# A change to a kernel

A Trainium2 kernel in raw Bass. Each change is traced through the code before it is run; then its result is given, and at the end why.

## The inputs

From the reference program:

~~~python
D_MODEL = 1024
BATCH = 1
SEQ = 1024
DEPTH = 1
DEC_BATCH = 8
DEC_SEQ = 8
PAST_LEN = 1024
PAGE_SIZE = 128
N_HEADS = 16
HEAD_DIM = 64
N_KV_HEADS = 4
GQA_GROUP = N_HEADS // N_KV_HEADS
WINDOW = 128
ATTN_BLOCK = WINDOW
Q_DIM = N_HEADS * HEAD_DIM
KV_DIM = N_KV_HEADS * HEAD_DIM
N_BUCKETS = 32
MAX_EXACT = N_BUCKETS // 2
MAX_DISTANCE = 128
D_CONV = D_MODEL
CONV_WIDTH = 31
N_GROUPS = 4
EXPERTS_PER_GROUP = 8
N_EXPERTS = N_GROUPS * EXPERTS_PER_GROUP
TOP_K = 2
D_EXPERT = 256
MOE_BLOCK = 128
EPS = 1e-6
IN_DIM = 2 * D_CONV + Q_DIM + 2 * KV_DIM + 2 * D_MODEL
SPLITS = [D_CONV, 2 * D_CONV, 2 * D_CONV + Q_DIM, 2 * D_CONV + Q_DIM + KV_DIM,
          2 * D_CONV + Q_DIM + 2 * KV_DIM, 2 * D_CONV + Q_DIM + 2 * KV_DIM + D_MODEL]
kernel_name = "hybrid_conformer_swa_hmoe_step"
_drawn_inputs = setup_inputs
def setup_inputs(seed: int = 0) -> dict:
    key = jax.random.key(seed)
    ks = jax.random.split(key, 28)
    def nrm(k, shape, scale):
        return jax.random.normal(k, shape, jnp.float32) * scale
    return {
        "x_prompt": nrm(ks[0], (BATCH, SEQ, D_MODEL), 1.0),
        "x_sample": nrm(ks[1], (DEC_BATCH, DEC_SEQ, D_MODEL), 1.0),
        "state_conv": nrm(ks[2], (DEC_BATCH, CONV_WIDTH - 1, D_CONV), 0.5),
        "cache_k": nrm(ks[3], (DEC_BATCH, WINDOW, N_KV_HEADS, HEAD_DIM), 1.0),
        "cache_v": nrm(ks[4], (DEC_BATCH, WINDOW, N_KV_HEADS, HEAD_DIM), 1.0),
        "norm_attn_g": 1.0 + nrm(ks[5], (D_MODEL,), 0.05),
        "w_in": nrm(ks[6], (D_MODEL, IN_DIM), D_MODEL ** -0.5),
        "q_norm_g": 1.0 + nrm(ks[7], (HEAD_DIM,), 0.05),
        "k_norm_g": 1.0 + nrm(ks[8], (HEAD_DIM,), 0.05),
        "rel_bias": nrm(ks[9], (N_BUCKETS, N_HEADS), 0.5),
        "attn_sinks": nrm(ks[10], (N_HEADS,), 0.5),
        "w_dw": nrm(ks[11], (CONV_WIDTH, D_CONV), CONV_WIDTH ** -0.5),
        "b_dw": nrm(ks[12], (D_CONV,), 0.02),
        "conv_ln_g": 1.0 + nrm(ks[13], (D_CONV,), 0.05),
        "conv_ln_b": nrm(ks[14], (D_CONV,), 0.02),
        "w_conv_out": nrm(ks[15], (D_CONV, D_MODEL), D_CONV ** -0.5),
        "b_conv_out": nrm(ks[16], (D_MODEL,), 0.02),
        "w_attn_out": nrm(ks[17], (Q_DIM, D_MODEL), Q_DIM ** -0.5),
        "w_out": nrm(ks[18], (D_MODEL, D_MODEL), D_MODEL ** -0.5),
        "norm_ffn_g": 1.0 + nrm(ks[19], (D_MODEL,), 0.05),
        "w_grp": nrm(ks[20], (D_MODEL, N_GROUPS), D_MODEL ** -0.5),
        "b_grp": nrm(ks[21], (N_GROUPS,), 0.01),
        "w_router": nrm(ks[22], (D_MODEL, N_EXPERTS), D_MODEL ** -0.5),
        "b_router": nrm(ks[23], (N_EXPERTS,), 0.01),
        "w_gate": nrm(ks[24], (N_EXPERTS, D_MODEL, D_EXPERT), D_MODEL ** -0.5),
        "w_up": nrm(ks[25], (N_EXPERTS, D_MODEL, D_EXPERT), D_MODEL ** -0.5),
        "w_down": nrm(ks[26], (N_EXPERTS, D_EXPERT, D_MODEL), D_EXPERT ** -0.5),
    }
def setup_inputs(seed=0):
    import zlib
    import numpy as np
    out = dict(_drawn_inputs(seed))
    spreads = {}
    factors = {'q_norm_g': 2.931,
     'attn_sinks': 7.774,
     'conv_ln_b': 3.376,
     'b_grp': 23.667,
     'b_router': 2.704}
    for name, (base, spread) in spreads.items():
        noise = np.random.default_rng([zlib.crc32(name.encode()), seed]).standard_normal(out[name].shape)
        drawn = base * np.exp(spread * noise) if base else spread * noise
        out[name] = jnp.asarray(drawn.astype(out[name].dtype))
    for name, factor in factors.items():
        out[name] = (out[name] * factor).astype(out[name].dtype)
    return out
~~~

## The kernel

This version passes the check below. Parts that the changes do not touch are left out, as marked.

~~~python
from contextlib import ExitStack
import numpy as np
import concourse.bass as bass
from concourse import mybir
F32 = mybir.dt.float32
F16 = mybir.dt.float16
I32 = mybir.dt.int32
U32 = mybir.dt.uint32
ALU = mybir.AluOpType
ACT = mybir.ActivationFunctionType
AX = mybir.AxisListType
ds = bass.ds
P = 128
D = 1024
KC = D // P
SEQ = 1024
NSEQ, DSEQ = 8, 8
T = SEQ + NSEQ * DSEQ
NT = SEQ // P
TT = NT + 1
TP = TT * P
THIRD = 364
TM = 3 * THIRD
TS = NSEQ * DSEQ
HS = TS // 2
SU = 8
HD, NH, NKV = 64, 16, 4
GQ = NH // NKV
KVW = NKV * HD
QKVW = D + 2 * KVW
WIN = 128
SW = WIN + HS
NB = 32
RW = 383
COPIES = 32
TAPS = 31
HIST = TAPS - 1
SLEN = HIST + DSEQ
GLU_W = HIST + SEQ + NSEQ * SLEN
COL_A, COL_B, COL_Q, COL_GA, COL_GB = 0, D, 2 * D, 2 * D + QKVW, 3 * D + QKVW
IN_DIM = 4 * D + QKVW
NG, EPG = 4, 8
# ... lines 43 to 48 stand in the diff
RP = 8 + NE
EPS = 1e-6
NEG = -1.0e30
S_X, S_W, S_H = 64.0, 128.0, 32.0
UNSCALE = 1.0 / (S_X * S_W)
class OnChip:
    pass
def mm3(pe, out, stat, mov, start, stop):
    pe.matmul(out, stat[0], mov[0], start=start, stop=False)
    pe.matmul(out, stat[0], mov[1], start=False, stop=False)
    return pe.matmul(out, stat[1], mov[0], start=False, stop=stop)
def rows_on_partitions(ap, count, width):
    return bass.AP(tensor=ap.tensor, offset=ap.offset, ap=[[0, count], [1, width]])
def high_weights(g):
    return g.big[:, 0:KC * QKVW // 2].bitcast(F16).rearrange("p (k n) -> p k n", k=KC)
def attention_phase(nc, sem, g, A):
    with ExitStack() as c:
        def sb(name, shape, dt):
            return c.enter_context(nc.sbuf_tensor(name, shape, dt))
        def ps(name, shape, dt):
            return c.enter_context(nc.psum_tensor(name, shape, dt))
        w_h, w_l = high_weights(g), g.w_qkv_l
        lent_h, lent_l = (buf[:].rearrange("p k n -> p (k n)").bitcast(F32) for buf in (g.oT_h, g.oT_l))
        x_in = lent_h[:, 0:4 * D].rearrange("p (a n) -> p a n", a=4)
        xg = lent_l[:, 0:2 * D].rearrange("p (a n) -> p a n", a=2)
# ... lines 74 to 122 left out
        w_high, w_low, sum_done, mean_done, rstd_done, xg_done, xT_done, x_high, xT_free = (
            sem("n_" + n) for n in ("w_high", "w_low", "sum", "mean", "rstd", "xg", "xT", "high", "xT_free"))
# ... lines 125 to 201 left out
        def _(pool):
# ... lines 203 to 218 left out
            for i0 in range(0, P, COPIES):
                pool.dma_start(bias[i0:i0 + COPIES],
                               bass.AP(tensor=A["dist_dram"].tensor, offset=P - 1 - i0,
# ... lines 222 to 230 left out
            for b4 in range(4):
                for r in range(GQ):
                    row = (b4 * GQ + r) * DSEQ
                    for own, first, count in ((0, 0, WIN), (1, WIN + b4 * DSEQ, DSEQ)):
                        pool.dma_start(g.s_bias[row:row + DSEQ, :, first:first + count],
                                       bass.AP(tensor=A["dist_dram"].tensor, offset=r * RW + P - 1 + own * WIN,
                                               ap=[[NH * RW - 1, DSEQ], [GQ * RW, NKV], [1, count]])).then_inc(sbias_ld, 16)
                    pool.dma_start(g.s_nsink[row:row + DSEQ, :],
                                   bass.AP(tensor=A["attn_sinks"].tensor, offset=r,
                                           ap=[[0, DSEQ], [GQ, NKV]]),
                                   allow_slow_non_contiguous=True).then_inc(ssnk_ld, 16)
            with pool.Fori(2, TT) as t:
# ... lines 243 to 246 left out
        def _(act):
# ... lines 248 to 255 left out
            def x_turned(t):
                act.wait_ge(xT_done, t + 1)
# ... lines 258 to 274 left out
            def split_qkv(t):
# ... lines 276 to 279 left out
                for half in range(2):
                    r = slice(half * HD, (half + 1) * HD)
# ... lines 282 to 352 left out
            with act.Fori(1, NT - 1) as t:
# ... lines 354 to 357 left out
        def _(dve):
# ... lines 359 to 361 left out
            dve.tensor_tensor(by_dist[:], psP[0:NH, 0:RW], mask[:], ALU.add).then_inc(dist_done, 1)
            def x_scale(t):
                dve.wait_ge(sum_done, t + 1)
                dve.tensor_scalar(x_ms[:, t:t + 1], x_ss[:, t:t + 1], 1.0 / D, EPS, ALU.mult, ALU.add).then_inc(mean_done, 1)
                dve.wait_ge(rstd_done, t + 1)
                dve.scalar_tensor_tensor(xg[:, t % 2], x_in[:, t % 4], x_rstd[:, t:t + 1], x_gain,
# ... lines 368 to 376 left out
            def mean_squares(t):
                dve.wait_ge(sq_done, t + 1)
                dve.tensor_reduce(ss[:], sq[:].rearrange("p (h d) -> p h d", d=HD), AX.X, ALU.add).then_inc(ss_done, 1)
                dve.wait_ge(ss_done, t + 1)
                dve.tensor_scalar(ms[:], ss[:], 1.0 / HD, EPS, ALU.mult, ALU.add).then_inc(ms_done, 1)
# ... lines 382 to 399 left out
            def split_qkv(t):
# ... lines 401 to 404 left out
                for half in range(2):
                    r = slice(half * HD, (half + 1) * HD)
# ... lines 407 to 411 left out
            def logits(t, grp, lo):
                n, s = 4 * t + grp, grp % 2
                dve.wait_ge(s_done, n + 1)
                dve.scalar_tensor_tensor(prob[:, s, :, lo:], psS[:, s, :, lo:], 1.0 / (S_X * S_X * 8.0),
                                         bias[:, grp * GQ:(grp + 1) * GQ, lo:], op0=ALU.mult,
                                         op1=ALU.add).then_inc(s_free, 1)
# ... lines 418 to 425 left out
            def denominator(t, grp):
# ... lines 427 to 429 left out
                dve.tensor_tensor(dent[:, s], den[:, s], esk[:, s], ALU.add).then_inc(dent_done, 1)
# ... lines 431 to 474 left out
            dve.memset(g.oT_h[:, :, T:TP], 0.0).then_inc(setup_done, 1)
            dve.memset(g.oT_l[:, :, T:TP], 0.0).then_inc(setup_done, 1)
# ... lines 477 to 507 left out
            with dve.Fori(1, NT) as t:
# ... lines 509 to 514 left out
        def _(pe):
# ... lines 516 to 519 left out
            def x_turn(t):
# ... lines 521 to 523 left out
                for k in range(KC):
                    last = pe.transpose(psT[:, k, :], xg[:, t % 2, k * P:(k + 1) * P], g.ident[:])
                last.then_inc(xT_done, 1)
            def early_pieces(t, pair):
                pe.wait_ge(w_low, 2 * pair + 2)
                for nb in range(3):
                    cols = slice(nb * 512, (nb + 1) * 512)
# ... lines 531 to 535 left out
            def half_piece(t, nb, half):
                if half == 0:
                    pe.wait_ge(proj_free, 3 * t + nb)
                cols = slice(nb * 512, (nb + 1) * 512)
# ... lines 540 to 653 left out
            with pe.Fori(1, NT - 1) as t:
# ... lines 655 to 661 left out
def conv_phase(nc, sem, g, A):
    with ExitStack() as c:
        def sb(name, shape, dt):
            return c.enter_context(nc.sbuf_tensor(name, shape, dt))
# ... lines 666 to 672 left out
        th = region[:, 2 * GLU_W:2 * GLU_W + TM]
# ... lines 674 to 724 left out
        def sample_oT(buf, r):
            rows = slice((r % 2) * HD, (r % 2 + 1) * HD)
            return buf[rows, :, SEQ:SEQ + TS].rearrange("d (a g e) n -> d a g e n", a=2, e=2)[:, :, :, r // 2]
# ... lines 728 to 760 left out
        def _(sp):
# ... lines 762 to 765 left out
            sp.sem_inc(w_ld, 16 * W32)
            with sp.Fori(W32, NP) as n:
# ... lines 768 to 771 left out
        def _(pool):
            pool.wait_ge(setup, 1)
            with pool.Fori(0, KC) as k:
# ... lines 775 to 791 left out
        def _(act):
# ... lines 793 to 803 left out
            def first_taps(k, p):
                act.wait_ge(glu_done, 2 * k + 1)
                act.wait_ge(even_done, k)
                act.sem_inc(taps_go, 1)
# ... lines 808 to 811 left out
                act.sem_inc(taps_go, 1)
                act.activation(y_odd, glu[:, p, 1:1 + SEQ], ACT.Copy,
                               scale=taps[:, ds(k, 1), 1:2].rearrange("p a b -> p (a b)")).then_inc(odd_done, 1)
            def sample_taps(k, p):
                act.wait_ge(glu_done, 2 * k + 2)
                act.sem_inc(taps_go, 1)
# ... lines 818 to 903 left out
            with act.Fori(1, KC // 2) as u:
# ... lines 905 to 944 left out
        def _(dve):
            dve.memset(glu[:, :, 0:HIST], 0.0).then_inc(setup, 1)
            dve.memset(ones[:], 1.0 / D).then_inc(setup, 1)
            dve.sem_inc(w_low, W32 - 1)
            dve.sem_inc(glu_free, 2)
# ... lines 950 to 954 left out
            def gated(i):
                dve.wait_ge(ex_mm, 2 * i + 2)
                dve.wait_ge(gb_out, i + 1)
                dve.scalar_tensor_tensor(thirds(gate_b[:]), thirds(gate_b[:]), 1.0, psa[:, :, 0:THIRD], op0=ALU.add,
                                         op1=ALU.mult).then_inc(v_out, 1)
            def chunk(k, p):
# ... lines 961 to 963 left out
                dve.scalar_tensor_tensor(glu[:, p, HIST:HIST + SEQ], th[:, 0:SEQ], 1.0, a_s[:, 0:SEQ],
                                         op0=ALU.add, op1=ALU.mult).then_inc(glu_done, 1)
                seqs = glu[:, p, HIST + SEQ:].rearrange("p (b n) -> p b n", b=NSEQ)
                dve.scalar_tensor_tensor(seqs[:, :, HIST:], th[:, SEQ:T].rearrange("p (b i) -> p b i", b=NSEQ), 1.0,
                                         a_s[:, SEQ:T].rearrange("p (b i) -> p b i", b=NSEQ),
                                         op0=ALU.add, op1=ALU.mult).then_inc(glu_done, 1)
            def sample_operands():
                for a in range(2):
                    rows = slice(a * HD, (a + 1) * HD)
                    dve.wait_ge(s_q_high, a + 1)
                    dve.scalar_tensor_tensor(s_qT_l[rows], ps_q[:, a], g.gq64[0:HD, 0:1], s_qT_h[rows],
                                             op0=ALU.mult, op1=ALU.subtract).then_inc(s_q_low, 1)
                dve.wait_ge(s_kn_high, 2)
                for a in range(2):
                    rows = slice(a * HD, (a + 1) * HD)
                    dve.scalar_tensor_tensor(s_kn_l[rows], ps_k[:, a], S_X, s_kn_h[rows],
# ... lines 980 to 989 left out
            def sample_softmax():
                for grp in range(NKV):
                    dve.wait_ge(s_mm, grp + 1)
                    dve.scalar_tensor_tensor(s_p[:, 2 * grp:2 * grp + 2], ps_s[:, grp % 2], 1.0 / (S_X * S_X * 8.0),
                                             g.s_bias[:, grp:grp + 1].to_broadcast([P, 2, SW]),
                                             op0=ALU.mult, op1=ALU.add).then_inc(s_logit, 1)
# ... lines 996 to 1006 left out
                dve.memset(y[:, :, T:TM], 0.0).then_inc(setup, 1)
# ... lines 1008 to 1010 left out
                dve.tensor_tensor(s_st[:, 5], s_st[:, 3], s_st[:, 4], ALU.add).then_inc(s_stat, 1)
# ... lines 1012 to 1036 left out
            def conv(k, p, u, first=False):
                seqs = glu[:, p, HIST + SEQ:].rearrange("p (b n) -> p b n", b=NSEQ)
                y_p = row(y, k)[:, 0:SEQ]
                y_s = row(y, k)[:, SEQ:T]
# ... lines 1041 to 1043 left out
                for j in range(2, TAPS):
# ... lines 1045 to 1048 left out
                    dve.scalar_tensor_tensor(y_j, glu[:, p, j:j + SEQ], tap, y_j, op0=ALU.mult,
                                             op1=ALU.add).then_inc(tap_done, 1)
# ... lines 1051 to 1061 left out
                dve.tensor_reduce(y_s, prods, AX.X, ALU.add).then_inc(tap_done, 1)
                dve.wait_ge(tap_done, NTAP * k + TAPS - 2)
                dve.tensor_tensor(y_p, y_p, y_odd, ALU.add).then_inc(tap_done, 1)
                dve.wait_ge(tap_done, NTAP * k + NTAP)
                dve.sem_inc(glu_free, 1)
# ... lines 1067 to 1083 left out
            with dve.Fori(1, KC // 2) as u:
# ... lines 1085 to 1101 left out
            dve.tensor_scalar(thirds(var), psb[:, :, 0:THIRD], EPS, None, ALU.add).then_inc(v_done, 1)
# ... lines 1103 to 1109 left out
            dve.tensor_scalar(var, var, -0.5, 1.5, ALU.mult, ALU.add).then_inc(r_done, 1)
# ... lines 1111 to 1113 left out
            def swish_low(k):
                dve.wait_ge(zi, k + 1)
                dve.wait_ge(zt, k + 1)
                dve.scalar_tensor_tensor(row(y, k), slot(work, k), 1.0, slot(work2, k), op0=ALU.add,
# ... lines 1118 to 1139 left out
        def _(pe):
            def product(n, pos, out, done, by_col, some=(0, 1, 2)):
                pe.wait_ge(w_low, n + W32)
                for s in some:
                    cols = slice(s * THIRD, (s + 1) * THIRD)
# ... lines 1145 to 1155 left out
            def half(j):
                return slice(HD * (j // 2), HD * (j // 2) + HD)
# ... lines 1158 to 1165 left out
            def sample_scores():
# ... lines 1167 to 1169 left out
                for grp in range(NKV):
                    r, heads = half(grp), slice(32 * (grp % 2), 32 * (grp % 2) + 32)
# ... lines 1172 to 1196 left out
            def sample_values():
# ... lines 1198 to 1200 left out
                for u in range(SU):
                    grp, h = u // 2, u % 2
                    cols = slice(grp * HD, (grp + 1) * HD)
                    for b4 in range(4):
                        rows = slice(32 * b4, 32 * b4 + 32)
                        mm3(pe, ps_o[rows, u], (s_pT_h[:, u, rows], s_pT_l[:, u, rows]),
                            (s_v_h[:, 4 * h + b4, cols], s_v_l[:, 4 * h + b4, cols]), True, False)
                        last = mm3(pe, ps_o[rows, u], (s_pn_h[:, u, rows], s_pn_l[:, u, rows]),
# ... lines 1209 to 1252 left out
            with pe.Fori(1, KC // 2) as u:
# ... lines 1254 to 1283 left out
def merge_phase(nc, sem, g, A):
    with ExitStack() as c:
        def sb(name, shape, dt):
            return c.enter_context(nc.sbuf_tensor(name, shape, dt))
# ... lines 1288 to 1325 left out
        def _(pool):
            by_chunk = A["gates"].rearrange("(i j) p n -> j p i n", i=2)
            with pool.Fori(0, KC) as j:
# ... lines 1329 to 1337 left out
        def _(act):
            act.sem_inc(out_a, 3)
# ... lines 1340 to 1355 left out
            with act.Fori(0, KC - 2) as j:
# ... lines 1357 to 1360 left out
            with act.Fori(KC - 2, KC) as j:
# ... lines 1362 to 1365 left out
        def _(dve):
            dve.memset(g.mT_h[:, :, TM:TP], 0.0).then_inc(lo, 1)
            dve.memset(g.mT_l[:, :, TM:TP], 0.0).then_inc(lo, 1)
            dve.sem_inc(g_used, 2)
            dve.sem_inc(w_low, 2)
            dve.sem_inc(w_free, 2)
# ... lines 1372 to 1380 left out
            def step(j, s):
# ... lines 1382 to 1384 left out
                dve.scalar_tensor_tensor(slot(u, n), gate_cols(j, 0, s), 1.0, slot(conv, n), op0=ALU.add,
                                         op1=ALU.mult).then_inc(u_done, 1)
                dve.wait_ge(u_done, n + 1)
                dve.scalar_tensor_tensor(slot(m, n), gate_cols(j, 1, s), UNSCALE, slot(u, n), op0=ALU.mult,
                                         op1=ALU.add).then_inc(m_done, 1)
# ... lines 1390 to 1392 left out
            def chunk(j):
# ... lines 1394 to 1397 left out
                dve.sem_inc(g_used, 1)
            with dve.Fori(0, KC - 2) as j:
                low(j)
                chunk(j)
            with dve.Fori(KC - 2, KC) as j:
                chunk(j)
        @block.tensor
        def _(pe):
            with pe.Fori(0, KC) as j:
                with pe.Fori(0, 3) as s:
# ... lines 1408 to 1416 left out
                pe.sem_inc(w_free, 1)
def ffn_phase(nc, sem, g, A):
    with ExitStack() as c:
        def sb(name, shape, dt):
            return c.enter_context(nc.sbuf_tensor(name, shape, dt))
        def ps(name, shape, dt):
            return c.enter_context(nc.psum_tensor(name, shape, dt))
        GU = 2 * DE
        HK = KC // 2
        W_GU, W_DN = KC * GU, 2 * D
        wo_h, wo_l = g.wo_h, g.wo_l
        xnT_f = g.xnT[:].rearrange("p a k n -> p (a k n)").bitcast(F32)
        big_f = g.big[:]
        gu32_a = sb("e_gu32", [P, 2, KC, GU], F32)
        d32_a = sb("e_d32", [P, 2, 2, D], F32)
        gu32 = [gu32_a[:, 0], gu32_a[:, 1]] + [s[:, 0:W_GU].rearrange("p (k n) -> p k n", k=KC) for s in (xnT_f, big_f)]
        d32 = [d32_a[:, 0], d32_a[:, 1]] + [s[:, W_GU:W_GU + W_DN].rearrange("p (k n) -> p k n", k=2)
                                            for s in (xnT_f, big_f)]
        gu = sb("e_gu", [P, 2, 2, KC, GU], F16)
        d = sb("e_d", [P, 2, 2, 2, D], F16)
        gu_h, gu_l, d_h, d_l = gu[:, 0], gu[:, 1], d[:, 0], d[:, 1]
        rest = W_GU + W_DN
        xg = xnT_f[:, rest:rest + 2 * D].rearrange("p (a n) -> p a n", a=2)
        th, sg, hid = (xnT_f[:, rest + 2 * D + i * DE:rest + 2 * D + (i + 1) * DE] for i in range(3))
        hT = xnT_f[:, rest + 2 * D + 3 * DE:rest + 2 * D + 4 * DE].bitcast(F16).rearrange("p (a k n) -> p a k n", a=2, k=2)
        hT_h, hT_l = hT[:, 0], hT[:, 1]
# ... lines 1443 to 1448 stand in the diff
        r_l = sb("o_r_l", [P, KC, RP], F16)
        rb = sb("o_rb", [P, RP], F32)
        hn = sb("o_hn", [P, 2, D], F32)
        y_o = hn
        room = sb("o_room", [P, W_GU + W_DN], F32)
        gu32.append(room[:, 0:W_GU].rearrange("p (k n) -> p k n", k=KC))
        d32.append(room[:, W_GU:].rearrange("p (k n) -> p k n", k=2))
        x_in = room[:, 0:3 * D].rearrange("p (a n) -> p a n", a=3)
        gain = room[:, 3 * D:4 * D]
        hnT_f = room[:, 4 * D:5 * D]
        hnT = hnT_f.bitcast(F16).rearrange("p (a k n) -> p a k n", a=2, k=KC)
        hnT_h, hnT_l = hnT[:, 0], hnT[:, 1]
        small = room[:, 5 * D:]
        lg = small[:, 0:TT * RP].rearrange("p (t n) -> p t n", n=RP)
        oh = small[:, TT * RP:TT * RP + 8 * NE].rearrange("p (k t n) -> p k t n", k=2, n=NE)
        picked = small[:, TT * RP + 8 * NE:TT * RP + 16 * NE].rearrange("p (k t n) -> p k t n", k=2, n=NE)
        em = picked[:, 0].rearrange("p t (g e) -> p t g e", g=NG)
        es = small[:, TT * RP + 16 * NE:TT * RP + 16 * NE + TT * EPG].rearrange("p (t n) -> p t n", n=EPG)
        r32 = hnT_f[:, 0:KC * RP].rearrange("p (k n) -> p k n", k=KC)
        ss = sb("o_ss", [P, 1], F32)
        ms = sb("o_ms", [P, 1], F32)
        rstd = sb("o_rstd", [P, 1], F32)
        iota = sb("r_iota", [P, NE], F32)
        upper = sb("r_upper", [P, P], F32)
# ... lines 1473 to 1476 left out
        gix = sb("r_gix", [P, TT, 8], U32)
# ... lines 1478 to 1481 left out
        eix = sb("r_eix", [P, TT, 8], U32)
# ... lines 1483 to 1486 left out
        prior = sb("r_prior", [P, 2, NE], F16)
# ... lines 1488 to 1491 left out
        base = sb("r_base", [P, 2, TT], F32)
        dest = sb("r_dest", [P, 2, TT], U32)
        pair = sb("r_pair", [P, 2, TT, 2], F32)
        ctl = sb("r_ctl", [1, NBLK + NOV + 1], I32)
        cnt = gain[0:1, 0:5 * NE].rearrange("p (a n) -> p a n", a=5)
        cnt_i = gain[0:1, 5 * NE:6 * NE + 2].bitcast(I32)
        late = gain[0:1, 7 * NE:7 * NE + 4 * NOV].rearrange("p (a n) -> p a n", a=4)
        cmp = hnT_f[0:1, 0:NOV * NE].rearrange("p (b n) -> p b n", b=NOV)
        psH = ps("o_psH", [P, 2, D], F32)
        psT = ps("o_psT", [P, KC, P], F32)
        psM = ps("o_psM", [P, 512], F32)
        psN = ps("o_psN", [P, 512], F32)
        psR = psM[:, 0:TT * NE].rearrange("p (t n) -> p t n", n=NE)
        psC = psH[:, 1, 0:NE]
        psX = psN[:, 0:2 * P].rearrange("p (k n) -> p k n", k=2)
        psL = psN[:, 2 * P:2 * P + RP]
        psG = psH[:, 0].rearrange("p (a n) -> p a n", a=2)
        psY = psH[:, 1]
        r_ld, rb_ld, gain_ld, iota_ld, upper_ld, unused_st = (
            sem("o_" + n) for n in ("r_ld", "rb_ld", "gain_ld", "iota_ld", "upper_ld", "unused_st"))
        x_ld = (sem("o_x_ld0"), sem("o_x_ld1"), sem("o_x_ld2"))
        mm, h_done, sum_done, mean_done, rstd_done, hn_done, hn_st, h_st = (
            sem("o_" + n) for n in ("mm", "h", "sum", "mean", "rstd", "hn", "hn_st", "h_st"))
        T_done, T_high, T_low, l_mm, l_done, r_cut = (
            sem("o_" + n) for n in ("T", "T_high", "T_low", "l_mm", "l", "r_cut"))
        picked_done = sem("r_picked")
# ... lines 1518 to 1523 stand in the diff
        d_ld = tuple(sem("e_d_ld" + n) for n in "abcdx")
        xg_ld = (sem("e_xg_ld0"), sem("e_xg_ld1"))
        y_st = (sem("e_y_st0"), sem("e_y_st1"))
        gu_high, gu_low = (sem("e_gu_high0"), sem("e_gu_high1")), (sem("e_gu_low0"), sem("e_gu_low1"))
        d_high, d_low = sem("e_d_high"), sem("e_d_low")
        xT_done, xT_high, xT_low, gu_mm, th_done, sg_done, hid_done = (
            sem("e_" + n) for n in ("xT", "xT_high", "xT_low", "gu_mm", "th", "sg", "hid"))
        hT_done, hT_high, hT_low, y_mm, y_out = (sem("e_" + n) for n in ("hT", "hT_high", "hT_low", "y_mm", "y_out"))
        idx_done, idx_y_done = sem("e_idx"), sem("e_idx_y")
        block = c.enter_context(nc.Block())
        halves = (slice(0, HK), slice(HK, KC))
        BATCHES = ((0, 4), (4, 7), (7, TT))
        PICKS = (1, 2, 4)
        MARKS = (1, 3, 6)
        def staged(i, v=0):
            if i < 7:
                return ((0, 16), (1, 16), (0, 32), (1, 32), (2, 16), (3, 16), (4, 16))[i]
            f = (i - 7) % 4
            return f, 16 * (v + (i - 7) // 4) + (48 if f < 2 else 32)
        def token(b):
            return pairs.bitcast(U32)[:, ds(b, 1), 0]
        def weight(b):
            return pairs[:, ds(b, 1), 1]
        def rounds(eng):
# ... lines 1548 to 1550 left out
        def _(sp):
# ... lines 1552 to 1556 left out
            def store_h(t):
                sp.wait_ge(h_done, t + 1)
                sp.dma_start(A["y_all"][t * P:(t + 1) * P, :], x_in[:, t % 3]).then_inc(h_st, 16)
# ... lines 1560 to 1566 left out
                    sp.wait_ge(d_low, used)
                sp.dma_start(d32[f], A["w_dn"][b].rearrange("p (k n) -> p k n", k=2)).then_inc(d_ld[f], 16)
            load_x(0)
            sp.dma_start(r32, A["w_rt"]).then_inc(r_ld, 16)
            sp.dma_start(gain, rows_on_partitions(A["norm_ffn_g"], P, D)).then_inc(gain_ld, 16)
            load_x(1)
            sp.dma_start(rb[:], rows_on_partitions(A["b_rt"], P, RP)).then_inc(rb_ld, 16)
            load_x(2)
            sp.dma_start(iota[:], A["c_iota"]).then_inc(iota_ld, 16)
            sp.dma_start(upper[:], A["c_upper"]).then_inc(upper_ld, 16)
            sp.dma_start(A["pair_dram"].rearrange("(p n) a -> p (n a)", p=P), A["c_unused"]).then_inc(unused_st, 16)
            load_expert(0, 0, 0)
            load_expert(1, 1, 0)
            for t in range(TT):
                store_h(t)
                if t + 3 < TT:
                    load_x(t + 3)
                if t == 4:
                    load_expert(2, 0, 1)
                if t == 6:
                    load_expert(3, 1, 2)
            sp.wait_ge(mm, TT)
            load_expert(4, 2, 0)
            load_expert(5, 3, 0)
            by_column = A["pair_dram"].rearrange("(p n) a -> n p a", p=P)
# ... lines 1592 to 1597 stand in the diff
                col = sp.value_load(ctl[0:1, NBLK + i:NBLK + i + 1], min_val=0, max_val=NCOL - 1)
                sp.dma_start(pairs[:, NE + 2 * i + 1], by_column[ds(col, 1)].rearrange("n p a -> (n p) a")).then_inc(late_ld, 16)
            sp.wait_ge(h_st, 16 * TT)
            sp.wait_ge(l_mm, TT)
            load_expert(6, 4, 0)
            for b in range(7, 12):
                load_expert(b, (b - 7) % 4, b - 3 if b > 10 else b - 4)
            def load_any(b, f):
                e = sp.value_load(ctl[0:1, ds(b, 1)], min_val=0, max_val=NE - 1)
                for half in range(2):
                    sp.wait_ge(gu_low[half], b - 3)
                    sp.dma_start(gu32[f][:, halves[half]].rearrange("p k n -> p (k n)"),
                                 A[("w_gu0", "w_gu1")[half]][ds(e, 1)].rearrange("a p n -> (a p) n")).then_inc(gu_ld[f][half], 16)
                sp.wait_ge(d_low, b - 3)
                sp.dma_start(d32[f].rearrange("p k n -> p (k n)"),
                             A["w_dn"][ds(e, 1)].rearrange("a p n -> (a p) n")).then_inc(d_ld[f], 16)
            with sp.Fori(1, few) as v:
                for q in range(4):
                    load_any(4 * v + 8 + q, (q + 1) % 4)
        @block.gpsimd
        def _(pool):
            def root(t):
                pool.wait_ge(mean_done, t + 1)
                pool.wait_ge(hn_done, t)
                pool.tensor_tensor(rstd[:], ms[:], g.neg_half[:, 0:1], ALU.pow).then_inc(rstd_done, 1)
            def store_hn(t):
                pool.wait_ge(hn_done, t + 1)
                pool.wait_ge(hn_st, 16 * t)
                pool.dma_start(A["hn_dram"][t * P:(t + 1) * P, :], hn[:, t % 2]).then_inc(hn_st, 16)
            def scatter_pairs(n):
                pool.wait_ge(slots_done, n + 1)
                for t in range(*BATCHES[n]):
                    rows = P if t < NT else TS
                    for k in range(2):
# ... lines 1632 to 1651 stand in the diff
                pool.sem_inc(scatter_go, 1)
# ... lines 1653 to 1658 stand in the diff
            pool.wait_ge(unused_st, 16)
            for t in range(TT):
                root(t)
                store_hn(t)
                if t == 6:
                    scatter_pairs(0)
            scatter_pairs(1)
            scatter_pairs(2)
            pool.wait_ge(hn_st, 16 * TT)
# ... lines 1668 to 1695 stand in the diff
            def turned(t):
                act.wait_ge(T_done, t + 1)
                act.wait_ge(l_mm, t)
                act.activation(hnT_h, psT[:], ACT.Copy, scale=S_X).then_inc(T_high, 1)
            def squares(t):
                act.wait_ge(h_done, t + 1)
                act.wait_ge(mean_done, t)
                if t > 1:
                    act.wait_ge(hn_st, 16 * (t - 1))
                act.activation(hn[:, t % 2], x_in[:, t % 3], ACT.Square, accum_out=ss[:]).then_inc(sum_done, 1)
            def exps(n):
                a, b = BATCHES[n]
                act.wait_ge(gexp, PICKS[n])
                act.activation(gex[:, a:b], gex[:, a:b], ACT.Exp).then_inc(gexp_out, 1)
                act.wait_ge(eexp, PICKS[n])
                act.activation(ratio[:, a:b], ratio[:, a:b], ACT.Exp).then_inc(eexp_out, 1)
            def cut(load, p, half):
                f, need = load
                act.wait_ge(gu_ld[f][half], need)
                act.activation(gu_h[:, p, halves[half]], gu32[f][:, halves[half]], ACT.Copy,
                               scale=S_W).then_inc(gu_high[half], 1)
            def cut_down(load, p):
                f, need = load
                act.wait_ge(d_ld[f], need)
                act.activation(d_h[:, p], d32[f], ACT.Copy, scale=S_W).then_inc(d_high, 1)
            def rows(b, p):
                act.wait_ge(xT_done, b + 1)
                act.activation(xT_h[:, p], psT[:], ACT.Copy, scale=S_X).then_inc(xT_high, 1)
            def gate(b, p):
                act.wait_ge(gu_mm, b + 1)
                act.wait_ge(sg_done, b)
                act.activation(th, psG[:, p, 0:DE], ACT.Tanh, scale=0.5 * UNSCALE).then_inc(th_done, 1)
            def hidden(b):
                act.wait_ge(hT_done, b + 1)
                act.wait_ge(y_mm, b)
                act.activation(hT_h, psX, ACT.Copy, scale=0.5 * UNSCALE * UNSCALE * S_H).then_inc(hT_high, 1)
# ... lines 1732 to 1738 stand in the diff
                gate(b, p)
                cut(staged(i + 2, v), p, 0)
                if not first or p:
                    result(b - 1, 1 - p, u if p else u - 1, first)
                rows(b + 2, p)
                hidden(b)
                cut(staged(i + 2, v), p, 1)
                if not first or p:
                    cut_down(staged(i + 1, v), 1 - p)
            act.wait_ge(r_ld, 16)
            act.activation(r_h[:], r32, ACT.Copy, scale=S_W).then_inc(r_cut, 1)
            for t in range(TT):
                if t:
                    turned(t - 1)
                squares(t)
                if t == 1:
                    cut(staged(0), 0, 0)
                    cut(staged(0), 0, 1)
                if t == 2:
                    cut_down(staged(0), 0)
                    cut(staged(1), 1, 0)
                if t == 3:
                    cut(staged(1), 1, 1)
                    cut_down(staged(1), 1)
# ... lines 1763 to 1768 left out
            rows(0, 0)
            rows(1, 1)
            for i in range(6):
                body(i, i, 0, i // 2, i < 2)
            few = rounds(act)
            with act.Fori(0, few) as v:
                for i in range(6, 10):
                    body(4 * v + i, i, v, 2 * v + i // 2)
            b, u = 4 * few + 6, 2 * few + 3
# ... lines 1778 to 1780 left out
            cut_down(staged(7, few), 1)
# ... lines 1782 to 1786 left out
        def _(dve):
# ... lines 1788 to 1792 left out
            def residual(t):
                dve.wait_ge(mm, t + 1)
                dve.wait_ge(x_ld[t % 3], 16 * (t // 3 + 1))
                dve.scalar_tensor_tensor(x_in[:, t % 3], psH[:, t % 2], UNSCALE, x_in[:, t % 3], op0=ALU.mult,
                                         op1=ALU.add).then_inc(h_done, 1)
            def mean(t):
                dve.wait_ge(sum_done, t + 1)
                dve.tensor_scalar(ms[:], ss[:], 1.0 / D, EPS, ALU.mult, ALU.add).then_inc(mean_done, 1)
# ... lines 1801 to 1807 left out
            def logits(t):
                dve.wait_ge(l_mm, t + 1)
                dve.scalar_tensor_tensor(lg[:, t], psL, UNSCALE, rb[:], op0=ALU.mult, op1=ALU.add).then_inc(l_done, 1)
            def pick(a, b):
# ... lines 1812 to 1822 left out
                done(dve.tensor_tensor(goh[:, a:b], iota[:, 0:NG].unsqueeze(1).to_broadcast([P, w, NG]),
# ... lines 1824 to 1826 left out
                done(dve.tensor_reduce(es[:, a:b], em[:, 0:w].rearrange("p t g e -> p t e g"), AX.X, ALU.add))
# ... lines 1828 to 1834 left out
            def mark(a, b):
                w, o = b - a, 3 if a == 7 else 0
                done(dve.tensor_copy(eid[:, :, a:b], eix[:, a:b, 0:2].rearrange("p t k -> p k t")))
                done(dve.scalar_tensor_tensor(eid[:, :, a:b], eid[:, :, a:b], float(NG),
                                              gi[:, a:b].unsqueeze(1).to_broadcast([P, 2, w]), op0=ALU.mult, op1=ALU.add))
                for k in range(2):
                    last = dve.tensor_tensor(oh[:, k, o:o + w], iota[:, 0:NE].unsqueeze(1).to_broadcast([P, w, NE]),
                                             eid[:, k, a:b].unsqueeze(2).to_broadcast([P, w, NE]), ALU.is_equal)
                done(last)
                last = dve.tensor_tensor(both[:, a:b], oh[:, 0, o:o + w], oh[:, 1, o:o + w], ALU.add)
# ... lines 1845 to 1848 left out
            def sum_before(n):
                b = BATCHES[n][0]
                dve.wait_ge(both_done, MARKS[n - 1])
                done(dve.tensor_reduce(prior_f[:], both[:, 0:b].rearrange("p t e -> p e t"), AX.X, ALU.add))
                dve.tensor_copy(prior[:, n - 1], prior_f[:]).then_inc(both_done, 1)
            def shares(n):
                a, b = BATCHES[n]
                dve.wait_ge(gexp_out, n + 1)
                done(dve.tensor_reduce(den[:, 0, a:b], gex[:, a:b], AX.X, ALU.add))
                dve.wait_ge(eexp_out, n + 1)
                done(dve.scalar_tensor_tensor(den[:, 1, a:b], ratio[:, a:b], 1.0, den[:, 0, a:b], op0=ALU.add,
# ... lines 1860 to 1865 left out
            def slots(n):
# ... lines 1867 to 1878 left out
                done(dve.tensor_reduce(rank[:, :, a:b], picked[:, :, 0:w], AX.X, ALU.add))
                done(dve.tensor_copy(rank_i[:, :, a:b], rank[:, :, a:b]))
                done(dve.tensor_scalar(level[:, :, a:b], rank_i[:, :, a:b], 7, None, ALU.arith_shift_right))
                done(dve.scalar_tensor_tensor(base[:, :, a:b], level[:, :, a:b], float(NE - P * NCOL), eid[:, :, a:b],
                                              op0=ALU.mult, op1=ALU.add))
                dve.scalar_tensor_tensor(dest[:, :, a:b], rank[:, :, a:b], float(NCOL), base[:, :, a:b], op0=ALU.mult,
                                         op1=ALU.add).then_inc(slots_done, 1)
            def control():
# ... lines 1887 to 1889 left out
                done(dve.tensor_scalar(cnt_i[:, 0:NE], psC[0:1], 1.0, float(BLK - 1), ALU.max, ALU.add))
# ... lines 1891 to 1893 left out
                done(dve.tensor_tensor_scan(cnt[:, 1], one[:], cnt[:, 0], 0.0, ALU.mult, ALU.add))
                done(dve.tensor_tensor(cnt[:, 2], cnt[:, 1], cnt[:, 0], ALU.subtract))
                which = iota[0:1, 0:NOV]
                done(dve.tensor_tensor(cmp, cnt[:, 1].unsqueeze(1).to_broadcast([1, NOV, NE]),
                                       which.unsqueeze(2).to_broadcast([1, NOV, NE]), ALU.is_le))
                done(dve.tensor_reduce(late[:, 0], cmp, AX.X, ALU.add))
                done(dve.tensor_tensor(cmp, iota[0:1].unsqueeze(1).to_broadcast([1, NOV, NE]),
                                       late[:, 0].unsqueeze(2).to_broadcast([1, NOV, NE]), ALU.is_equal))
                done(dve.tensor_tensor(cmp, cmp, cnt[:, 2].unsqueeze(1).to_broadcast([1, NOV, NE]), ALU.mult))
                done(dve.tensor_reduce(late[:, 1], cmp, AX.X, ALU.add))
                done(dve.tensor_tensor(late[:, 1], which, late[:, 1], ALU.subtract))
                done(dve.scalar_tensor_tensor(late[:, 1], late[:, 1], float(NE), late[:, 0], op0=ALU.mult, op1=ALU.add))
                done(dve.tensor_scalar(late[:, 1], late[:, 1], float(NE), float(NCOL - 1), ALU.add, ALU.min))
                done(dve.tensor_scalar(late[:, 0], late[:, 0], float(NE - 1), None, ALU.min))
                dve.tensor_copy(ctl[:, 0:NE], iota[0:1])
# ... lines 1909 to 1911 left out
                done(dve.tensor_scalar(cnt_i[:, NE:NE + 1], cnt[:, 1, NE - 1:NE], 13.0, None, ALU.add))
# ... lines 1913 to 1922 left out
            def rows(b, p):
# ... lines 1924 to 1926 left out
            def gate(b, p):
                dve.wait_ge(th_done, b + 1)
                dve.scalar_tensor_tensor(sg, th, 1.0, psG[:, p, 0:DE], op0=ALU.add, op1=ALU.mult).then_inc(sg_done, 1)
# ... lines 1930 to 1936 left out
            def body(b, i, first=False):
# ... lines 1938 to 1940 left out
                rows(b + 2, p)
# ... lines 1942 to 1993 left out
            dve.memset(xg, 0.0).then_inc(xg_zero, 1)
            control()
            rows(0, 0)
            rows(1, 1)
            for i in range(6):
                body(i, i, i == 0)
            few = rounds(dve)
            with dve.Fori(0, few) as v:
                for i in range(6, 10):
                    body(4 * v + i, i)
            b = 4 * few + 6
# ... lines 2005 to 2010 left out
        def _(pe):
            def quarter(t, i):
                cols = slice(i // 2 * 512, (i // 2 + 1) * 512)
# ... lines 2014 to 2021 left out
                for k in range(KC):
                    last = pe.transpose(psT[:, k, :], hn[:, t % 2, k * P:(k + 1) * P], g.ident[:])
                last.then_inc(T_done, 1)
            def route(t):
                pe.wait_ge(T_low, t + 1)
                pe.wait_ge(l_done, t)
                for k in range(KC):
                    last = mm3(pe, psL, (hnT_h[:, k, :], hnT_l[:, k, :]), (r_h[:, k, :], r_l[:, k, :]), k == 0,
                               k == KC - 1)
                last.then_inc(l_mm, 1)
            def ranks(n):
                a, b = BATCHES[n]
                pe.wait_ge(both_done, MARKS[n])
                for t in range(a, b):
                    if n:
                        pe.matmul(psR[:, t], ones[:], prior[:, n - 1], start=True, stop=False)
                    for s in range(a, t):
                        pe.matmul(psR[:, t], ones[:], both[:, s], start=s == 0, stop=False)
                    last = pe.matmul(psR[:, t], upper_h[:], both[:, t], start=t == 0, stop=True)
                last.then_inc(rank_mm, 1)
            def totals():
                a, b = BATCHES[-1]
                pe.matmul(psC, ones[:], prior[:, 1], start=True, stop=False)
                for s in range(a, b):
# ... lines 2046 to 2052 stand in the diff
                last.then_inc(xT_done, 1)
            def gate_up(b, p, first=False):
                pe.wait_ge(gu_low[0], b + 1)
                pe.wait_ge(gu_low[1], b + 1)
                pe.wait_ge(xT_low, b + 1)
                if not first:
                    pe.wait_ge(hid_done, b - 1)
                for k in range(KC):
                    last = mm3(pe, psG[:, p], (xT_h[:, p, k, :], xT_l[:, p, k, :]),
                               (gu_h[:, p, k], gu_l[:, p, k]), k == 0, k == KC - 1)
                last.then_inc(gu_mm, 1)
            def turn_hidden(b):
                pe.wait_ge(hid_done, b + 1)
                pe.wait_ge(hT_low, b)
                for k in range(2):
                    last = pe.transpose(psX[:, k, :], hid[:, k * P:(k + 1) * P], g.ident[:])
                last.then_inc(hT_done, 1)
            def down(b, p):
                pe.wait_ge(d_low, b + 1)
                pe.wait_ge(hT_low, b + 1)
                pe.wait_ge(y_out, b)
                for n in range(2):
                    cols = slice(n * 512, (n + 1) * 512)
                    for k in range(2):
                        last = mm3(pe, psY[:, cols], (hT_h[:, k, :], hT_l[:, k, :]),
# ... lines 2078 to 2110 left out
            few = rounds(pe)
            with pe.Fori(0, few + 1) as v:
# ... lines 2113 to 2118 left out
            b = 4 * few + 6
# ... lines 2120 to 2126 left out
def program(nc, arrays, debug=None):
    A = dict(arrays)
    A["dist_dram"] = nc.dram_tensor("dist_dram", [COPIES * NH, RW], F32).ap()
    A["gates"] = nc.dram_tensor("gates", [2 * KC, P, TM], F32).ap()
    A["hn_dram"] = nc.dram_tensor("hn_dram", [TP, D], F32).ap()
    A["pair_dram"] = nc.dram_tensor("pair_dram", [P * NCOL, 2], F32).ap()
    g = OnChip()
    with ExitStack() as c:
        def sb(name, shape, dt, ctx=c):
            return ctx.enter_context(nc.sbuf_tensor(name, shape, dt))
        held = []
        def sem(name):
            held.append(nc.alloc_semaphore(name=name))
            return held[-1]
# ... lines 2141 to 2150 left out
        xnT = g.xnT = sb("xnT", [P, 2, KC, TP], F16)
# ... lines 2152 to 2184 left out
def unused_slots():
    pairs = np.zeros((P * NCOL, 2), np.float32)
    pairs[:, 0] = np.full(P * NCOL, T, np.uint32).view(np.float32)
    return pairs.reshape(P, -1)
def layout(x_prompt, x_sample, state_conv, cache_k, cache_v, norm_attn_g, w_in, q_norm_g, k_norm_g, rel_bias,
# ... lines 2190 to 2194 left out
    x_all[SEQ:T] = x_sample.reshape(TS, D)
    def chunks(w):
        return w.reshape(KC, P, -1, P).transpose(2, 1, 0, 3).reshape(-1, P, KC * P)
    def by_channel(v):
        return v.reshape(KC, P).T
# ... lines 2200 to 2213 left out
    return {k: np.ascontiguousarray(v) for k, v in {
# ... lines 2215 to 2219 left out
        "stateT": state_conv.transpose(2, 0, 1), "tapsT": w_dw.T.reshape(KC, P, TAPS).transpose(1, 0, 2),
# ... lines 2221 to 2229 left out
OUTPUTS = {"y_all": (TP, D), "sc_prompt": (D, HIST), "ck_prompt": (WIN, KVW), "cv_prompt": (WIN, KVW),
           "sc_sample": (D, NSEQ, HIST), "ck_sample": (NSEQ, WIN, KVW), "cv_sample": (NSEQ, WIN, KVW)}
def kernel(**inputs):
# ... lines 2233 to 2241 left out
    y = r["y_all"]
    kv = (WIN, NKV, HD)
    return (y[0:SEQ].reshape(1, SEQ, D), y[SEQ:T].reshape(NSEQ, DSEQ, D), r["sc_prompt"].T.reshape(1, HIST, D),
# ... lines 2245 to 2247 left out
~~~

## The check

Each version is built for the chip and then run in the instruction-level simulator with its race detector on. The run must end, and the outputs must be finite and agree with the reference within bounds. A version can fail by a data race, a semaphore race, a deadlock, NaN or inf, wrong values, a read of memory that it has not written, or a refusal by the build. The simulator fills memory that was never written with NaN and refuses most reads of bytes that still belong to an earlier tile. The race detector takes semaphore waits and drains, with what follows from them, as order. Queue order serves between TensorE's matmuls and transposes, except in the row-tile case below; on another engine it does not order a compute instruction's write after an earlier compute instruction's read, whatever the distance. It also counts as data races, when nothing orders them, two engines on one PSUM bank and 32-partition quadrant, reads included; two matmuls from different row tiles of one tiling mode into one bank and quadrant; and two Pool instructions in which different Q7 cores both read or both write the same 16 partitions, the cores being counted from each operand's start partition. A wait on an engine's compute instruction covers its earlier compute instructions. Most reads of SBUF or PSUM bytes last written under another tensor's name are refused, padding included.

## Change 1, to the kernel above

~~~diff
--- before.py
+++ after.py
@@ -43,6 +43,7 @@
 NE = NG * EPG
 DE = 256
 BLK = 128
+LOW = 96
 NOV = 16
 NBLK = NE + 2 * NOV
 NCOL = (T + BLK - 1) // BLK * NE + 1
@@ -1443,6 +1444,8 @@
         xT = big_f[:, rest:rest + 2 * D].bitcast(F16).rearrange("p (b a k n) -> p b a k n", b=2, a=2, k=KC)
         xT_h, xT_l = xT[:, 0], xT[:, 1]
         pairs = big_f[:, rest + 2 * D:rest + 2 * D + 2 * NBLK].rearrange("p (b a) -> p b a", a=2)
+        pairs_up = sb("e_pairs_up", [BLK - LOW, NE, 2], F32)
+        nobody = sb("e_nobody", [BLK - LOW, 1], U32)
         idx = sb("e_idx", [P, 2], U32)
         idx_y = sb("e_idx_y", [P, 2], U32)
         r_h = sb("o_r_h", [P, KC, RP], F16)
@@ -1518,6 +1521,7 @@
         step, gexp, gexp_out, eexp, eexp_out, both_done, rank_mm, slots_done, toks, scat, ctl_done = (
             sem("r_" + n) for n in ("step", "gexp", "gexp_out", "eexp", "eexp_out", "both", "rank_mm", "slots", "toks",
                                     "scat", "ctl"))
+        up_ld, nobody_done = sem("e_up_ld"), sem("e_nobody")
         pairs_ld, late_ld, xg_zero, all_out = sem("e_pairs_ld"), sem("e_late_ld"), sem("e_xg_zero"), sem("e_all_out")
         gather_go, scatter_go = sem("e_gather_go"), sem("e_scatter_go")
         gu_ld = tuple((sem("e_gu_ld0" + n), sem("e_gu_ld1" + n)) for n in "abcdx")
@@ -1592,6 +1596,7 @@
             sp.dma_start(pairs[:, NE:].rearrange("p b a -> p (b a)"), A["c_unused"][:, 0:4 * NOV]).then_inc(late_ld, 16)
             sp.wait_ge(scat, 16 * 2 * TT)
             sp.dma_start(pairs[:, 0:NE], A["pair_dram"].rearrange("(p n) a -> p n a", p=P)[:, 0:NE]).then_inc(pairs_ld, 16)
+            sp.dma_start(pairs_up[:], A["pair_dram"].rearrange("(p n) a -> p n a", p=P)[LOW:BLK, 0:NE]).then_inc(up_ld, 16)
             few = rounds(sp)
             sp.wait_ge(late_ld, 16)
             for i in range(NOV):
@@ -1632,20 +1637,43 @@
                         pool.indirect_dma_start(out=A["pair_dram"],
                                                 out_offset=bass.IndirectOffsetOnAxis(ap=dest[0:rows, k, t:t + 1], axis=0),
                                                 in_=pair[0:rows, k, t, :], in_offset=None).then_inc(scat, 16)
-            def gather(b, p, u, first=False):
-                if not first:
-                    pool.wait_ge(xg_ld[p], 16 * u)
+            def own_tokens(b):
+                return ((slice(0, LOW), pairs.bitcast(U32)[0:LOW, b, 0:1]),
+                        (slice(LOW, BLK), pairs_up[:].bitcast(U32)[:, b, 0:1]))
+            def gather_own(b):
+                p, u = b % 2, b // 2
+                if b > 1:
+                    pool.wait_ge(xg_ld[p], 32 * u)
+                    pool.wait_ge(xT_done, b - 1)
+                for rows, tokens in own_tokens(b):
+                    pool.indirect_dma_start(out=xg[rows, p], out_offset=None, in_=A["hn_dram"],
+                                            in_offset=bass.IndirectOffsetOnAxis(ap=tokens, axis=0),
+                                            bounds_check=T - 1, oob_is_err=False).then_inc(xg_ld[p], 16)
+            def scatter_own(b):
+                p, u = b % 2, b // 2
+                if b > 1:
+                    pool.wait_ge(y_st[p], 32 * u)
+                pool.wait_ge(y_out, b + 1)
+                for rows, tokens in own_tokens(b):
+                    pool.indirect_dma_start(out=A["y_all"], out_offset=bass.IndirectOffsetOnAxis(ap=tokens, axis=0),
+                                            in_=y_o[rows, p], in_offset=None, compute_op=ALU.add,
+                                            bounds_check=T - 1, oob_is_err=False).then_inc(y_st[p], 16)
+            def gather(b, p, u):
+                pool.wait_ge(xg_ld[p], 32 * u)
                 pool.tensor_copy(idx[:, p:p + 1], token(b)).then_inc(idx_done, 1)
                 pool.wait_ge(idx_done, b + 1)
-                if not first:
-                    pool.wait_ge(xT_done, b - 1)
+                pool.wait_ge(xT_done, b - 1)
                 pool.sem_inc(gather_go, 1)
                 pool.indirect_dma_start(out=xg[:, p], out_offset=None, in_=A["hn_dram"],
                                         in_offset=bass.IndirectOffsetOnAxis(ap=idx[:, p:p + 1], axis=0),
                                         bounds_check=T - 1, oob_is_err=False).then_inc(xg_ld[p], 16)
-            def scatter(b, p, u, first=False):
-                if not first:
-                    pool.wait_ge(y_st[p], 16 * u)
+                pool.wait_ge(xg_ld[p], 32 * u + 16)
+                pool.sem_inc(gather_go, 1)
+                pool.indirect_dma_start(out=xg[LOW:BLK, p], out_offset=None, in_=A["hn_dram"],
+                                        in_offset=bass.IndirectOffsetOnAxis(ap=nobody[:, 0:1], axis=0),
+                                        bounds_check=T - 1, oob_is_err=False).then_inc(xg_ld[p], 16)
+            def scatter(b, p, u):
+                pool.wait_ge(y_st[p], 32 * u)
                 pool.tensor_copy(idx_y[:, p:p + 1], token(b)).then_inc(idx_y_done, 1)
                 pool.wait_ge(idx_y_done, b + 1)
                 pool.wait_ge(y_out, b + 1)
@@ -1653,6 +1681,12 @@
                 pool.indirect_dma_start(out=A["y_all"],
                                         out_offset=bass.IndirectOffsetOnAxis(ap=idx_y[:, p:p + 1], axis=0),
                                         in_=y_o[:, p], in_offset=None, compute_op=ALU.add,
+                                        bounds_check=T - 1, oob_is_err=False).then_inc(y_st[p], 16)
+                pool.wait_ge(y_st[p], 32 * u + 16)
+                pool.sem_inc(scatter_go, 1)
+                pool.indirect_dma_start(out=A["y_all"],
+                                        out_offset=bass.IndirectOffsetOnAxis(ap=nobody[:, 0:1], axis=0),
+                                        in_=y_o[LOW:BLK, p], in_offset=None, compute_op=ALU.add,
                                         bounds_check=T - 1, oob_is_err=False).then_inc(y_st[p], 16)
             pool.iota(pair[:].bitcast(U32)[:, :, :, 0], [[0, 2], [P, TT]], base=0, channel_multiplier=1).then_inc(toks, 1)
             pool.wait_ge(toks, 1)
@@ -1668,28 +1702,32 @@
             pool.wait_ge(h_st, 16 * TT)
             pool.wait_ge(xg_zero, 1)
             pool.wait_ge(pairs_ld, 16)
-            gather(0, 0, 0, True)
-            gather(1, 1, 0, True)
-            gather(2, 0, 1)
-            gather(3, 1, 1)
-            gather(4, 0, 2)
-            gather(5, 1, 2)
-            scatter(0, 0, 0, True)
-            gather(6, 0, 3)
-            scatter(1, 1, 0, True)
-            gather(7, 1, 3)
-            scatter(2, 0, 1)
+            pool.wait_ge(up_ld, 16)
+            for b in range(6):
+                gather_own(b)
+            scatter_own(0)
+            gather_own(6)
+            scatter_own(1)
+            gather_own(7)
+            scatter_own(2)
+            for b in range(8, NE - 4):
+                gather_own(b)
+                scatter_own(b - 5)
+            pool.iota(nobody[:], [[0, 1]], base=T, channel_multiplier=0).then_inc(nobody_done, 1)
+            pool.sem_inc(idx_done, NE - 4)
+            pool.sem_inc(idx_y_done, NE - 9)
             few = rounds(pool)
+            pool.wait_ge(nobody_done, 1)
             pool.wait_ge(late_ld, 16 * NOV + 16)
-            with pool.Fori(0, few) as v:
+            with pool.Fori(NE // 4 - 3, few) as v:
                 for q in range(4):
                     gather(4 * v + 8 + q, q % 2, 2 * v + 4 + q // 2)
                     scatter(4 * v + 3 + q, (q + 1) % 2, 2 * v + (q + 3) // 2)
             for q in range(5):
                 scatter(4 * few + 3 + q, (q + 1) % 2, 2 * few + (q + 3) // 2)
-            pool.wait_ge(y_st[0], 32 * few + 64)
+            pool.wait_ge(y_st[0], 64 * few + 128)
             pool.sem_inc(all_out, 1)
-            pool.wait_ge(y_st[1], 32 * few + 64)
+            pool.wait_ge(y_st[1], 64 * few + 128)
             pool.sem_inc(all_out, 1)
         @block.scalar
         def _(act):
@@ -1732,7 +1770,7 @@
             def result(b, p, u, first=False):
                 act.wait_ge(y_mm, b + 1)
                 if not first:
-                    act.wait_ge(y_st[p], 16 * u)
+                    act.wait_ge(y_st[p], 32 * u)
                 act.activation(y_o[:, p], psY, ACT.Copy, scale=weight(b)).then_inc(y_out, 1)
             def body(b, i, v, u, first=False):
                 p = i % 2
@@ -2046,7 +2084,7 @@
                     last = pe.matmul(psC, ones[:], both[:, s], start=False, stop=s == b - 1)
                 last.then_inc(rank_mm, 1)
             def turn(b, p, u):
-                pe.wait_ge(xg_ld[p], 16 * u + 16)
+                pe.wait_ge(xg_ld[p], 32 * u + 32)
                 pe.wait_ge(xT_low, b)
                 for k in range(KC):
                     last = pe.transpose(psT[:, k, :], xg[:, p, k * P:(k + 1) * P], g.ident[:])
~~~

### Trace

1. The hunks, in order.
- `LOW = 96`: a row split of each 128-row block.
- New SBUF tensors `pairs_up` [32, 32, 2] F32 and `nobody` [32, 1] U32.
- New semaphores `up_ld`, `nobody_done`.
- SP: a DMA of `pair_dram` rows 96..127, columns 0..31, into `pairs_up`, +16 on `up_ld`.
- Pool: new `own_tokens`, `gather_own`, `scatter_own`, two indirect DMAs per block with indices read straight from `pairs` and `pairs_up`; `gather` and `scatter` lose `first`, wait on 32*u; `gather` gains a second DMA indexed by `nobody`.
- Pool: `scatter` gains the same second DMA from `y_o[LOW:BLK, p]`.
- Pool order: blocks 0..27 gathered and 0..22 scattered in static code; `iota` into `nobody`; `sem_inc` on `idx_done` (28) and `idx_y_done` (23); the loop starts at v = 5; final waits 64*few + 128.
- ACT `result`: waits `y_st[p]` at 32*u.
- PE `turn`: waits `xg_ld[p]` at 32*u + 32.

2. Writers of the new index tensors. `pairs_up` is filled after `sp.wait_ge(scat, 16 * 2 * TT)`, as is `pairs[:, 0:NE]`. Source and destination are both [32, 32, 2] F32. Pool reads it after `pool.wait_ge(up_ld, 16)`, a semaphore with one DMA on it. Static blocks go up to b = 27, inside NE = 32 columns. `nobody` is written by `pool.iota(...).then_inc(nobody_done, 1)` and first read in the loop, after `pool.wait_ge(nobody_done, 1)`. Every value is T = 1088, above `bounds_check=T - 1`, so those DMAs move no rows. The index operand `pairs.bitcast(U32)[0:LOW, b, 0:1]` is one element per partition from partition 0; `pairs_up` indices lie on partitions 0..31 while the data lies on 96..127. The Trainium skill does not say whether the two ranges have to match, so that stays an open risk of refusal.

3. `xg_ld` in `gather_own`. Block 0 issues two DMAs on `xg_ld[0]` with no wait between them, each +16. Can a wait be met by a mix of increments? The Trainium skill, DMA: Bandwidth & Descriptors, warns that with two DMAs in flight on one semaphore a partial count can be filled by the later one. The first waits on this semaphore in the static part are `turn(0)` at 32*0 + 32 = 32 and `gather_own(2)` at 32*1 = 32. Both need the full pair. Block 2's pair is issued only after `pool.wait_ge(xg_ld[p], 32 * u)` and `pool.wait_ge(xT_done, b - 1)`, which follows the PE's wait at 32, so nothing overshoots 32 early. Block 27: p = 1, u = 13, wait 416 = 13 earlier odd blocks × 32. `xT_done` ≥ 26 means `turn(25)` finished reading `xg[:, 1]`. The two destinations, rows 0..95 and 96..127, are disjoint.

4. Loop entry. v = 32 // 4 − 3 = 5, q = 0: `gather(28, 0, 14)` waits 448 = 14 even blocks (0..26) × 32. `idx_done` stands at 28 from `sem_inc`; the copy makes 29 = b + 1. `scatter(23, 1, 11)` waits `y_st[1]` at 352 = odd blocks 1..21, eleven × 32. `idx_y_done` is 23, then 24 = b + 1. The static loop ends at `gather_own(27)`, `scatter_own(22)`, so nothing is skipped or doubled. The loop needs few ≥ 6. The lines of `rounds` are left out; blocks 0..31 are the experts' own blocks and the last is 4*few + 7, which covers them only for few ≥ 6.

5. The loop's intermediate waits. In `gather`, `pool.wait_ge(xg_ld[p], 32 * u + 16)` comes with one DMA in flight, so 464 for block 28 is met by that DMA alone. It orders the full write of `xg[:, p]` before the `nobody` DMA that names `xg[LOW:BLK, p]`. `scatter` has the same shape with `y_st[p]` at 32*u + 16. The tail scatters 4*few + 3 .. 4*few + 7; in all 4*few + 8 blocks, 2*few + 4 per parity, × 32 = 64*few + 128, the final waits. ACT's `result(b)` with u = b // 2 waits 32*u, which covers both reads of `y_o[:, p]` by block b − 2. No count deadlocks.

6. `scatter_own`, within one block. The body is `for rows, tokens in own_tokens(b): pool.indirect_dma_start(out=A["y_all"], ..., compute_op=ALU.add, ...)`. Both DMAs name `A["y_all"]` as destination, both read and write it, and no wait stands between them. The same skill page states that two DMAs on one queue are not ordered and that an accumulating DMA beside another access of the same bytes can lose a write. The question is whether the bytes coincide. The rows of block b are slots of one expert, `dest = rank * NCOL + base`, and a token takes one rank per expert, its two picks being different experts. So rows 0..95 and 96..127 carry different tokens; unused slots carry T and are dropped. With 2176 picks over 32 experts, about 68 each, the upper rows are mostly unused. The actual rows written by the two DMAs are disjoint. A race report here would need the detector to count the whole of `y_all` as the footprint.

7. `scatter_own`, across blocks. Block b waits `y_st[p]` at 32*u, the completion of block b − 2, and `y_out` ≥ b + 1. Is block b − 1 ordered before block b? `y_out` ≥ b + 1 follows ACT's `result(b)`, which waits `y_st[p]` for the same parity only. PE `down(b)` waits `y_out` ≥ b, which follows `result(b - 1)` and so covers scatter b − 3. In the old code `gather(b+5)` stood between scatters and waited on `xg_ld`, `idx_done` and `xT_done`, none of which follows block b − 1's `y_st`; the removed `tensor_copy` waits added no such order either. So adjacent scatters of opposite parity have no wait between them before the change, nor in `scatter_own` after it. A token in both blocks b − 1 and b is possible only if its two experts sit in adjacent columns. `mark` forms `eid = eix * NG + gi`, so two experts of one group differ by a multiple of 4. Adjacent own blocks therefore never share a token; blocks four apart are ordered through the b − 2 chain. The kernel relies on real row footprints here: a whole-tensor footprint would already have flagged scatters b − 1 and b in the passing version. That resolves step 6 the same way: disjoint rows, no race.

8. Neighbours on Pool. `pool.iota(nobody...)` follows DMA issues; the next Pool datapath instruction, the copy into `idx`, comes after `wait_ge(nobody_done, 1)`. The two `sem_inc` lines come before any wait on those semaphores and on the waiting engine. `idx[:, p]` is rewritten only after the 32*u wait, which covers its last reader. The `sem_inc(gather_go, 1)` and `scatter_go` counts change; no printed line waits on them.

9. Space. The new tensors add 256 B and 4 B per partition; the phase total cannot be formed from the printed lines.

10. Weighing. No printed line gives a certain fault. The riskiest new access is the unordered pair of accumulating DMAs into `y_all` in `scatter_own`, closed by distinct tokens per block and by `wait_ge(y_st[p], 32 * u)` for the full pair. Remaining risks: a semaphore complaint about two DMAs on one counter, and a refusal of offset-partition index operands or space. The forecast is a pass.

Verdict before the run: it passes the check (chance of passing: 66 in 100).

### Result

The version passed the check. It also gave the right result on a Trainium2 chip.

## Why change 1 passed

A near version failed with a data race:

~~~text
RaceCondition: Single-core race (core 0)
WRITE(xnT) without proper synchronization with prior op WRITE(xnT) that updates e_xg_ld0 to 528, but this WRITE only waited on e_xg_ld0 >= 512 since its last clear or decrement (33 increments before that are not counted). Both are SDMA packets (numbered per (queue, engine) ring, over the whole run, in the order their producers registered them): prior is packets on SWDGE queue 0 (qPoolDynamic) engines 0,1,2,3,4,5,6,7,8,9,10,11,12,13,14,15 (#232 on engine 0); current is packets on SWDGE queue 0 (qPoolDynamic) engines 0,1,2,3,4,5,6,7,8,9,10,11,12,13,14,15 (#233 on engine 0): the two DMAs spray th [cut]
[cut]
~~~

From that version to this one:

~~~diff
--- before.py
+++ after.py
@@ -1668,4 +1668,6 @@
                                         in_offset=bass.IndirectOffsetOnAxis(ap=idx[:, p:p + 1], axis=0),
                                         bounds_check=T - 1, oob_is_err=False).then_inc(xg_ld[p], 16)
+                pool.wait_ge(xg_ld[p], 32 * u + 16)
+                pool.sem_inc(gather_go, 1)
                 pool.indirect_dma_start(out=xg[LOW:BLK, p], out_offset=None, in_=A["hn_dram"],
                                         in_offset=bass.IndirectOffsetOnAxis(ap=nobody[:, 0:1], axis=0),
@@ -1681,4 +1683,6 @@
                                         in_=y_o[:, p], in_offset=None, compute_op=ALU.add,
                                         bounds_check=T - 1, oob_is_err=False).then_inc(y_st[p], 16)
+                pool.wait_ge(y_st[p], 32 * u + 16)
+                pool.sem_inc(scatter_go, 1)
                 pool.indirect_dma_start(out=A["y_all"],
                                         out_offset=bass.IndirectOffsetOnAxis(ap=nobody[:, 0:1], axis=0),
@@ -1707,14 +1711,14 @@
             gather_own(7)
             scatter_own(2)
-            for b in range(8, NE):
+            for b in range(8, NE - 4):
                 gather_own(b)
                 scatter_own(b - 5)
             pool.iota(nobody[:], [[0, 1]], base=T, channel_multiplier=0).then_inc(nobody_done, 1)
-            pool.sem_inc(idx_done, NE)
-            pool.sem_inc(idx_y_done, NE - 5)
+            pool.sem_inc(idx_done, NE - 4)
+            pool.sem_inc(idx_y_done, NE - 9)
             few = rounds(pool)
             pool.wait_ge(nobody_done, 1)
             pool.wait_ge(late_ld, 16 * NOV + 16)
-            with pool.Fori(NE // 4 - 2, few) as v:
+            with pool.Fori(NE // 4 - 3, few) as v:
                 for q in range(4):
                     gather(4 * v + 8 + q, q % 2, 2 * v + 4 + q // 2)
~~~

The weakest place is the extra DMA at the end of the loop's `gather`. It writes `xg[LOW:BLK, p]`, inside the `xg[:, p]` that the DMA before it fills, and `xg` is a view of `xnT_f`, hence `WRITE(xnT)` in the message.

The near version issued the two with no wait between them. Its loop began at v = 32 // 4 − 2 = 6, so its first call was `gather(32, 0, 16)`, which waits `xg_ld[0]` at 32 × 16 = 512. The full gather lifts it to 528. The message gives those numbers: a write that waited only for `e_xg_ld0 >= 512`, against a prior write updating it to 528. The message numbers the two #232 and #233 on engine 0 of the Pool queue, so the second is the DMA issued next, the `nobody` DMA. By the code its indices are all T = 1088, above `bounds_check=T - 1`, yet the overlap was reported; harm on a chip is not run.

The message puts both DMAs on SWDGE queue 0 and still reports the race, and the Trainium skill, "DMA: Bandwidth & Descriptors", agrees: a shared queue does not order a DMA's write after an earlier DMA's write of the same bytes; a wait on the completion semaphore does. `pool.wait_ge(xg_ld[p], 32 * u + 16)` supplies that order, 528 for block 32, with one DMA in flight. `scatter` got the matching `y_st[p]` wait; a race without it is not run. `gather_own` needs no such wait: rows 0..95 and 96..127 are disjoint.

The trace in hindsight. Step 5 decided it: it named the 32*u + 16 wait as what orders the write of `xg[:, p]` before the `nobody` DMA, the line whose absence the near version's race points to. The counts 416, 448, 464, 352 and 64*few + 128 recompute.

The pass settles, for these inputs, the index operands on partitions 0..31 (step 2), two DMAs on one semaphore (step 3), the unwaited accumulates into `y_all` (step 6) and space (step 9).

Step 4 rested on the left-out `rounds`. Steps 6 and 7 rested on an inferred row-level footprint in the detector and on partly left-out `pick` lines. Step 10 ranked the `scatter_own` pair riskiest; no run shows a race there.

To carry over. When a DMA is added only to keep a semaphore count even, check whether its destination pattern overlaps that of the DMA issued before it, even if every index is out of bounds. Where it does, look for a wait on the earlier DMA's full 16 between the two.
